# A change to a kernel

A Trainium2 kernel in raw Bass. Each change is traced through the code before it is run; then its result is given, and at the end why.

## The inputs

From the reference program:

~~~python
D_MODEL = 2048
BATCH = 1
SEQ = 512
DEPTH = 2
CHUNK = 64
HEAD_DIM = 64
D_MIX = D_MODEL
A_HEADS = (D_MIX // 2) // HEAD_DIM
A_WIDTH = A_HEADS * HEAD_DIM
A_LEFT_CHUNKS = 8
A_BAND = (A_LEFT_CHUNKS + 1) * CHUNK
MAX_REL_DIST = 128
B_HEADS = (D_MIX - A_WIDTH) // HEAD_DIM
B_WIDTH = B_HEADS * HEAD_DIM
B_KV_HEADS = max(1, B_HEADS // 8)
B_KV_WIDTH = B_KV_HEADS * HEAD_DIM
B_WINDOW = 128
B_BAND_CHUNKS = max(1, B_WINDOW // CHUNK)
B_BAND = B_BAND_CHUNKS * CHUNK
ROPE_THETA = 10000.0
EPS = 1e-6
NEG = -1e30
COL_SIZES = [A_WIDTH, A_WIDTH, A_WIDTH, A_WIDTH, B_WIDTH, B_KV_WIDTH, B_KV_WIDTH, B_WIDTH]
D_IN = sum(COL_SIZES)
SPLITS = [int(v) for v in np.cumsum(COL_SIZES)[:-1]]
kernel_name = "hybrid_chunked_relbias_swa_sink_gated"
_drawn_inputs = setup_inputs
def setup_inputs(seed: int = 0) -> dict:
    key = jax.random.key(seed)
    ks = jax.random.split(key, 8)
    x = jax.random.normal(ks[0], (BATCH, SEQ, D_MODEL), jnp.float32)
    norm_g = 1.0 + 0.02 * jax.random.normal(ks[1], (DEPTH, D_MODEL), jnp.float32)
    w_in = jax.random.normal(ks[2], (DEPTH, D_MODEL, D_IN), jnp.float32) * (D_MODEL ** -0.5)
    a_rel_bias = 0.1 * jax.random.normal(ks[3], (DEPTH, A_HEADS, 2 * MAX_REL_DIST + 1), jnp.float32)
    b_sinks = 0.5 * jax.random.normal(ks[4], (DEPTH, B_HEADS), jnp.float32)
    w_out = jax.random.normal(ks[5], (DEPTH, D_MIX, D_MODEL), jnp.float32) * (D_MIX ** -0.5)
    final_norm_g = 1.0 + 0.02 * jax.random.normal(ks[6], (D_MODEL,), jnp.float32)
    return {"x": x, "norm_g": norm_g, "w_in": w_in, "a_rel_bias": a_rel_bias,
            "b_sinks": b_sinks, "w_out": w_out, "final_norm_g": final_norm_g}
def setup_inputs(seed=0):
    import zlib
    import numpy as np
    out = dict(_drawn_inputs(seed))
    spreads = {}
    factors = {'norm_g': 8.0, 'a_rel_bias': 8.0, 'b_sinks': 8.0, 'final_norm_g': 2.79}
    for name, (base, spread) in spreads.items():
        noise = np.random.default_rng([zlib.crc32(name.encode()), seed]).standard_normal(out[name].shape)
        drawn = base * np.exp(spread * noise) if base else spread * noise
        out[name] = __import__('jax').numpy.asarray(drawn.astype(out[name].dtype))
    for name, factor in factors.items():
        out[name] = (out[name] * factor).astype(out[name].dtype)
    return out
~~~

## The kernel

This version passes the check below. Parts that the changes do not touch are left out, as marked.

~~~python
from contextlib import ExitStack
import numpy as np
import concourse.bass as bass
from concourse import mybir
F32 = mybir.dt.float32
F32R = mybir.dt.float32r
ALU = mybir.AluOpType
ACT = mybir.ActivationFunctionType
P = 128
SEQ = 512
D_MODEL = 2048
DEPTH = 2
HEAD_DIM = 64
CHUNK = 64
# ... lines 15 to 17 left out
REL = 257
EPS = 1e-6
ROPE_THETA = 10000.0
SCALE = HEAD_DIM ** -0.5
NEG = -1e30
LOWEST = 3.0e38
KT = D_MODEL // P
QT = SEQ // P
PAIRS = A_WIDTH // P
PTS = 4
KC = KT // PTS
A_SLOTS = 4 * PAIRS
IN_TILES = (4 * A_WIDTH + 2 * B_WIDTH + 2 * KV_WIDTH) // P
# ... lines 31 to 34 left out
E_B = 4
E_LAYER = PAIRS * (E_A + E_B)
# ... lines 37 to 47 stand in the diff
        def sb(name, shape, dt=F32):
            return ctx.enter_context(nc.sbuf_tensor(name, shape, dt))
        def bank(name):
            return ctx.enter_context(nc.psum_tensor(name, [P, SEQ], F32))
        def sem(name):
            return ctx.enter_context(nc.semaphore(name))
        act_hi = sb("act_hi", [P, KT, SEQ], F32R)
        act_lo = sb("act_lo", [P, KT, SEQ], F32R)
        xy = sb("xy", [P, KT, SEQ])
        w_raw = sb("w_raw", [P, 2, KT * P])
        w_hi = sb("w_hi", [P, 2, KT * P], F32R)
        w_lo = sb("w_lo", [P, 2, KT * P], F32R)
# ... lines 60 to 64 left out
        pt_hi = sb("pt_hi", [P, PT_COLS], F32R)
# ... lines 66 to 68 left out
        rstd = sb("rstd", [P, SEQ])
# ... lines 70 to 75 left out
        gain_sb = sb("gain_sb", [P, (DEPTH + 1) * KT])
        nsink = sb("nsink", [P, DEPTH * 2 * PAIRS])
        psink = sb("psink", [P, DEPTH * 2 * PAIRS])
# ... lines 79 to 86 left out
        t_q, t_k, t_sw, t_ot, t_gate, t_graw = (temp[:, i, :] for i in range(6))
        t_v = t_q
        res = [t_q, t_k]
        sq = [t_sw, t_ot]
        acc = [t_graw, t_gate]
        ext_sb = temp[0:2 * PAIRS * DEPTH, 0:2, :].rearrange("p a b -> p (a b)")[:, 0:EXT]
        a_v = v_st[:, 0:1024].rearrange("p (t c) -> p t c", t=QT)
        b_v = v_st[:, :].rearrange("p (g t c) -> p g t c", g=2, t=QT)
        ps_proj = [bank("ps_proj0"), bank("ps_proj1")]
        ps_s = [bank("ps_s0"), bank("ps_s1")]
        ps_t = [bank("ps_t0"), bank("ps_t1")]
        ps_o = [bank("ps_o0"), bank("ps_o1")]
        const_in = sem("const_in")
        const_set = sem("const_set")
# ... lines 101 to 107 stand in the diff
        h_hi_done = sem("h_hi_done")
        h_lo_done = sem("h_lo_done")
# ... lines 110 to 117 stand in the diff
        rstd_done = sem("rstd_done")
        tanh_done = sem("tanh_done")
# ... lines 120 to 144 left out
        y_hi_done = sem("y_hi_done")
# ... lines 146 to 149 left out
        out_made = [sem("out_made0"), sem("out_made1")]
        gained = sem("gained")
        carried = sem("carried")
        out_stored = sem("out_stored")
        xT_v = xT.rearrange("(k p) s -> p k s", p=P)
# ... lines 155 to 159 left out
        def pair_a(L, a):
            return L * (2 * PAIRS) + a
# ... lines 162 to 173 left out
        def xy_tile(j):
            if isinstance(j, int):
                return xy[:, j, :]
            return xy[:, bass.ds(j, 1), :].rearrange("p o s -> p (o s)")
        def turned_views(kind, pt, ps, e):
            if kind == "a":
                i = e % QT
                first = pt[:, i * P:(i + 1) * P]
# ... lines 182 to 190 stand in the diff
        def _(sp):
            def prefetch(T, s):
                sp.wait_ge(w_lo_done, T * PTS + (s + 1) * PTS)
                sp.dma_start(w_raw[:, s % 2, :], w_v[bass.ds(T * P + (s + 2) * P, P), :]).then_inc(w_in[s % 2], 16)
            def load_strips(L, a):
                pair = ext[bass.ds((L * PAIRS + a) * 2, 2), :]
                top = bass.AP(tensor=pair.tensor, offset=pair.offset, ap=[[1, 64], [EXT, 2], [1, SEQ]])
                end = bass.AP(tensor=pair.tensor, offset=pair.offset + 64, ap=[[1, 64], [EXT, 2], [1, SEQ - CHUNK]])
                sp.dma_start(strips[0:64, :, :], top).then_inc(strips_in, 16)
                sp.dma_start(strips[64:P, :, 0:SEQ - CHUNK], end).then_inc(strips_in, 16)
            def load_residual(L, j, par):
                sp.dma_start(res[par], xs[bass.ds(L * (KT * P) + j * P, P), :]).then_inc(res_in[par], 16)
            def store_x(L, j):
                sp.wait_ge(x_ready, L * KT + (j + (KT + 1)))
                sp.dma_start(xs[bass.ds(L * (KT * P) + (j + KT) * P, P), :], xy[:, j, :]
                             if isinstance(j, int) else xy[:, bass.ds(j, 1), :].rearrange("p o s -> p (o s)")
# ... lines 207 to 231 stand in the diff
                        prefetch(T + u * 4, s)
                    load_strips(L, u)
                for s in range(4):
                    prefetch(T + A_SLOTS, s)
                with sp.Fori(1, PAIRS) as u:
                    for s in range(2):
                        prefetch(T + (u * 2 + (A_SLOTS + 2)), s)
                sp.wait_ge(q_done, pair_b(L, PAIRS))
                sp.wait_ge(x_stored, L * (16 * OUT_TILES) + 16)
# ... lines 241 to 244 left out
                with sp.Fori(1, OUT_TILES // 2) as o:
                    for s in range(2):
                        store_x(L, o * 2 + (s - 2))
                        load_residual(L, o * 2 + s, s)
                        prefetch(T + (o * 2 + IN_TILES), s)
# ... lines 250 to 256 stand in the diff
        @block.tensor
        def _(pe):
            def product(dst, n, k, start, stop):
                wh = w_hi[:, n % 2, k * P:(k + 1) * P]
                wl = w_lo[:, n % 2, k * P:(k + 1) * P]
# ... lines 262 to 274 stand in the diff
            def wait_bank(T, s):
                pe.wait_ge(proj_free, T + (s - 1))
            def turn_v(v):
                pe.wait_ge(proj_free, v)
                for t in range(QT):
                    mm = pe.transpose(ps_o[0][:, t * P:(t + 1) * P], t_v[:, t * P:(t + 1) * P], eye_sb[:, :])
                mm.then_inc(v_turned, 1)
            def scores_a(g, v, e0, e):
# ... lines 283 to 289 left out
                dst = ps_s[e % 2][:, 0:n]
# ... lines 291 to 312 left out
            def scores_b(g, v, e0, e, kv):
# ... lines 314 to 319 left out
                for i in (2 * j, 2 * j + 1):
# ... lines 321 to 325 left out
                    mm = pe.matmul(dst, qs, k_lo2[:, kv, keys], start=False, stop=True)
                mm.then_inc(s_done, 1)
            def turn_b(e0, e):
# ... lines 329 to 333 left out
                for i in (2 * j, 2 * j + 1):
                    for half in range(2):
# ... lines 336 to 338 left out
                        mm = pe.transpose(ps_t[e % 2][:, c:c + P], probs[:, e % 2, src:src + P], eye_sb[:, :])
                        c += P
                mm.then_inc(turned, 1)
            def values_b(v, e0, h, kv):
                if h == 0:
                    pe.wait_ge(v_done, v + 1)
                pe.wait_ge(pt_done, e0 + (h + 1) * 2)
                for kt in range(QT):
# ... lines 347 to 353 stand in the diff
                if att is None:
                    return
                kind, g, v, e0, kv = att
                if kind == "a":
                    if p in PV_A:
                        values_a(v, e0, PV_A.index(p))
                    if 2 <= p < 2 + E_A:
                        turn_a(e0, p - 2)
                    if p < E_A:
                        scores_a(g, v, e0, p)
                else:
                    if p in PV_B:
                        values_b(v, e0, PV_B.index(p), kv)
                    if 2 <= p < 2 + E_B:
                        turn_b(e0, p - 2)
                    if p < E_B:
                        scores_b(g, v, e0, p, kv)
# ... lines 371 to 379 left out
            def mean_square(L):
                for par in range(2):
                    pe.wait_ge(acc_done[par], L * (KT // 2) + KT // 2)
                pe.matmul(ps_s[0][:, :], ones_sb[:, :], acc[0], start=True, stop=False)
                pe.matmul(ps_s[0][:, :], ones_sb[:, :], acc[1], start=False, stop=True).then_inc(ms_done, 1)
            pe.sem_inc(proj_done, 1)
            pe.wait_ge(const_set, N_SET)
            pe.wait_ge(const_in, 16 * N_CONST)
# ... lines 388 to 398 stand in the diff
                unit(T + A_SLOTS, 4, att_a(L, PAIRS - 1), True)
                unit(T + (A_SLOTS + 4), 2, att_b(L, 0, 0), True)
# ... lines 401 to 403 left out
                    unit(T + (u * 2 + (A_SLOTS + 2)), 2, att_b(L, u - 1, 1), False)
                O = T + IN_TILES
# ... lines 406 to 417 stand in the diff
                    for s in range(2):
                        wait_bank(O + o * 2, s)
                        for pt in range(PTS):
                            project(O + o * 2, s, pt)
            mean_square(DEPTH)
        @block.scalar
# ... lines 424 to 432 stand in the diff
                act.wait_ge(v_turned, v + 1)
                copy(v_st[:, 0:1024].rearrange("p (t r c) -> p t r c", t=QT, c=64)[:, :, 0::3, :],
                     ps_o[0][:, :].rearrange("p (t r c) -> p t r c", t=QT, c=64)).then_inc(v_hi_done, 1)
            def hi_v_b(v):
                act.wait_ge(v_turned, v + 1)
                for kv in range(2):
                    src = ps_o[0][:, :].rearrange("p (t r c) -> p t r c", t=QT, c=64)[:, :, kv, :]
                    copy(b_v[:, kv, :, 0:64], src)
                    last = copy(b_v[:, kv, :, 128:192], src)
                last.then_inc(v_hi_done, 1)
            def hi_q(src_ready, g, reverse):
                src_ready()
                for h in range(2):
                    rows = slice(64 * h, 64 * h + 64)
                    dst = q_st[rows, h, :].rearrange("p (t c) -> p t c", t=QT)
                    src = t_q[rows, :].rearrange("p (t c) -> p t c", t=QT)
                    last = copy(dst, src[:, :, ::-1] if reverse else src, scale=SCALE)
                last.then_inc(q_hi_done, 1)
            def hi_k(src_ready):
                src_ready()
                for h in range(2):
                    for half in range(2):
                        last = copy(k_hi2[64 * half:64 * half + 64, h, :], t_k[64 * h:64 * h + 64, :])
                last.then_inc(k_hi_done, 1)
            def swap(T, s, src):
                act.wait_ge(proj_free, T + (s + 1))
                for r in range(4):
# ... lines 460 to 479 stand in the diff
                for t in range(2):
                    nc.scalar.activation(rows[t], rows[t], ACT.Exp, bias=nmax[:, e % 2, t:t + 1], scale=-1.0,
# ... lines 482 to 487 stand in the diff
                last.then_inc(normed, 1)
            def half_out(g, h):
                act.wait_ge(o_done, g * 2 + (h + 1))
                copy(t_ot[64 * h:64 * h + 64, :], ps_o[h][64 - 64 * h:128 - 64 * h, :]).then_inc(o_half, 1)
# ... lines 492 to 500 stand in the diff
                    half_out(g, pv.index(p))
# ... lines 502 to 511 stand in the diff
                nc.scalar.activation(sq[par], xy_tile(j), ACT.Square).then_inc(sq_done, 1)
            def unit(T, L, slots, att, last, nxt):
# ... lines 514 to 520 stand in the diff
                            hi_v_b(att[2])
# ... lines 522 to 528 stand in the diff
                    if p == 8:
                        hi_q(lambda: act.wait_ge(proj_free, T + 2), g, True)
                    if p == 13:
                        hi_k(lambda: act.wait_ge(proj_free, T + 3))
                if kind == "b0":
                    if p == 8:
                        swap(T, 1, t_q)
                    if p == 10:
                        hi_q(lambda: act.wait_ge(rope_done, L * ROPES + 1), g, False)
                    if p == 12:
                        swap(T, 2, t_k)
                    if p == 14:
                        hi_k(lambda: act.wait_ge(rope_done, L * ROPES + 2))
                if kind == "b":
                    if p == 4:
                        swap(T, 0, t_q)
                    if p == 6:
                        hi_q(lambda: act.wait_ge(rope_done, v), g, False)
            def root(L):
                act.wait_ge(ms_done, L + 1)
                nc.scalar.activation(rstd[:, :], ps_s[0][:, :], ACT.Sqrt, scale=1.0 / D_MODEL,
# ... lines 550 to 560 stand in the diff
            with act.Fori(0, DEPTH) as L:
                T = tile0(L)
                act.wait_ge(proj_done, T + 1)
                for k in range(KT):
                    act.wait_ge(x_ready, L * KT + (k + 1))
                    nc.scalar.activation(act_hi[:, k, :], xy[:, k, :], ACT.Copy,
                                         scale=gain_sb[:, bass.ds(L * KT + k, 1)]).then_inc(h_hi_done, 1)
# ... lines 568 to 577 stand in the diff
                unit(T + (A_SLOTS + 4), L, 2, att_b(L, 0, 0), "vb", ("b", pair_b(L, 1), L * ROPES + 3))
# ... lines 579 to 584 left out
                O = T + IN_TILES
                att = att_b(L, PAIRS - 1, 1)
                def hi_y(k):
                    if k == 0:
                        act.wait_ge(proj_done, O + 1)
# ... lines 590 to 611 stand in the diff
                        for pt in range(PTS):
                            split_w(O + o * 2, s + 1, pt)
                            if pt == 0:
                                square(L, o * 2 + (s - 1), o + (s - 1), 1 - s)
# ... lines 616 to 622 stand in the diff
        def _(dve):
            def low(dst, src, hi, scale=None):
                if scale is None:
                    return nc.vector.tensor_tensor(dst, src, hi, ALU.subtract)
                return nc.vector.scalar_tensor_tensor(out=dst, in0=src, scalar=scale, in1=hi, op0=ALU.mult,
                                                      op1=ALU.subtract)
            def split_w(T, s, c):
# ... lines 630 to 638 stand in the diff
                for h in range(2):
                    own, other = slice(64 * h, 64 * h + 64), slice(64 - 64 * h, 128 - 64 * h)
                    dst = q_st[other, h, :].rearrange("p (t c) -> p t c", t=QT)
                    hi = q_st[own, h, :].bitcast(F32).rearrange("p (t c) -> p t c", t=QT)
                    src = t_q[own, :].rearrange("p (t c) -> p t c", t=QT)
                    last = low(dst, src[:, :, ::-1] if reverse else src, hi, SCALE)
                last.then_inc(q_done, 1)
            def lo_k(v):
                dve.wait_ge(k_hi_done, v + 1)
                for h in range(2):
                    own = slice(64 * h, 64 * h + 64)
                    for half in range(2):
                        last = low(k_lo2[64 * half:64 * half + 64, h, :], t_k[own, :], k_hi2[own, h, :].bitcast(F32))
# ... lines 652 to 710 left out
            def gated(g, tile):
                dve.wait_ge(o_sum, g * 2 + 2)
                dve.wait_ge(gate_done, g + 1)
                nc.vector.tensor_tensor(xy_tile(tile), xy_tile(tile), t_gate, ALU.mult).then_inc(y_done, 1)
            def gate(g):
                dve.wait_ge(tanh_done, g + 1)
                nc.vector.scalar_tensor_tensor(out=t_gate, in0=t_gate, scalar=1.0, in1=t_graw, op0=ALU.add,
                                               op1=ALU.mult).then_inc(gate_done, 1)
            def take_sinks(L, b):
                col = (L * PAIRS + b) * 2
# ... lines 721 to 729 stand in the diff
                    take_sinks(L, ab)
                if p < steps:
                    if kind == "a":
                        bias_a(v, L * PAIRS + ab, e0, p)
                    else:
                        bias_b(e0, p)
                if p in pv:
                    h = pv.index(p)
                    sum_halves(g, h, tile)
                    if h == 1:
# ... lines 740 to 751 stand in the diff
                        lo_q(g, True)
                    if p == 12:
                        take(T, 2, t_k)
                    if p == 13:
                        lo_k(v)
                if kind == "b0":
                    if p == 8:
                        take(T, 1, t_q)
                    if p == 10:
                        lo_q(g, False)
                    if p == 12:
                        take(T, 2, t_k)
                    if p == 14:
                        lo_k(v)
                if kind == "b":
                    if p == 4:
                        take(T, 0, t_q)
                    if p == 6:
                        lo_q(g, False)
            def unit(T, L, slots, att, ab, tile, last, nxt):
                for s in range(slots):
                    for pt in range(PTS):
# ... lines 774 to 780 stand in the diff
                            if last == "vb":
# ... lines 782 to 788 stand in the diff
                nc.vector.tensor_tensor(xy_tile(j), ps_proj[par][:, :], res[par], ALU.add
                                        ).then_inc(x_ready, 1)
                dve.wait_ge(x_ready, L * KT + (KT + 1 + j))
                dve.sem_inc(proj_free, 1)
            def sum_odd(L, j, half):
                dve.wait_ge(sq_done, L * KT + (j + 1))
                if isinstance(half, int) and half == 0:
                    nc.vector.tensor_copy(acc[1], sq[1]).then_inc(acc_done[1], 1)
                else:
                    dve.wait_ge(acc_done[1], L * (KT // 2) + half)
                    nc.vector.tensor_tensor(acc[1], acc[1], sq[1], ALU.add).then_inc(acc_done[1], 1)
            def invert_root(L):
                dve.wait_ge(sqrt_done, L + 1)
                nc.vector.reciprocal(rstd[:, :], rstd[:, :]).then_inc(rstd_done, 1)
                dve.wait_ge(rstd_done, L + 1)
            nc.vector.memset(ones_sb[:, :], 1.0).then_inc(const_set, 1)
            nc.vector.memset(eps_sb[:, :], EPS).then_inc(const_set, 1)
            nc.vector.memset(mask_b[0:64, 0:128], 0.0).then_inc(const_set, 1)
            nc.vector.memset(mask_b[64:P, 64:192], 0.0).then_inc(const_set, 1)
# ... lines 808 to 822 stand in the diff
                T = tile0(L)
                for k in range(KT):
                    dve.wait_ge(h_hi_done, L * KT + (k + 1))
                    low(act_lo[:, k, :], xy[:, k, :], act_hi[:, k, :].bitcast(F32),
                        gain_sb[:, bass.ds(L * KT + k, 1)]).then_inc(h_lo_done, 1)
# ... lines 828 to 837 stand in the diff
                    unit(T + u * 4, L, 4, att_a(L, u - 1), u - 1, u - 1, "va", ("a", pair_a(L, u), L * V_LAYER + u))
                unit(T + A_SLOTS, L, 4, att_a(L, PAIRS - 1), PAIRS - 1, PAIRS - 1, "va",
                     ("b0", pair_b(L, 0), L * V_LAYER + PAIRS))
# ... lines 841 to 849 left out
                O = T + IN_TILES
                att = att_b(L, PAIRS - 1, 1)
                def lo_y(k):
# ... lines 853 to 876 stand in the diff
                        for s in range(2):
                            for pt in range(PTS):
                                if pt == 0:
                                    residual(L, o * 2 + (s - 1), o + (s - 1), 1 - s, O + (o * 2 + (s - 1)))
# ... lines 881 to 888 left out
                residual(L, OUT_TILES - 1, OUT_TILES // 2 - 1, 1, O + (OUT_TILES - 1))
# ... lines 890 to 896 stand in the diff
        @block.gpsimd
        def _(pool):
            def sum_even(L, j, half):
                pool.wait_ge(sq_done, L * KT + (j + 1))
                if isinstance(half, int) and half == 0:
                    carry_wait(pool)
                    nc.gpsimd.tensor_copy(acc[0], sq[0]).then_inc(acc_done[0], 1)
                else:
                    pool.wait_ge(acc_done[0], L * (KT // 2) + half)
                    nc.gpsimd.tensor_tensor(acc[0], acc[0], sq[0], ALU.add).then_inc(acc_done[0], 1)
            def rope(T, s, src, r):
                pool.wait_ge(swapped, r + 1)
                nc.gpsimd.tensor_tensor(src, src, cos_sb[:, :], ALU.mult).then_inc(rope_cos, 1)
                nc.gpsimd.tensor_tensor(t_sw, t_sw, sin_sb[:, :], ALU.mult).then_inc(rope_cos, 1)
# ... lines 911 to 917 stand in the diff
                rope(None, None, t_k, L * ROPES + 1)
                pool.wait_ge(turned, step_b(L, 0))
                carry_wait(pool)
                for c in (0, 256):
                    last = nc.gpsimd.memset(probs[:, :, c:c + CHUNK], 0.0)
                last.then_inc(pads_zero, 1)
                with pool.Fori(1, PAIRS) as b:
                    rope(None, None, t_q, L * ROPES + (b + 1))
                for k in range(0, KT, 2):
                    pool.wait_ge(y_hi_done, L * KT + (k + 1))
                    nc.gpsimd.tensor_tensor(act_lo[:, k, :], xy[:, k, :], act_hi[:, k, :].bitcast(F32),
                                            ALU.subtract).then_inc(y_lo_done[0], 1)
                sum_even(L + 1, 0, 0)
# ... lines 931 to 938 stand in the diff
    inv = f32(1.0) / (f32(ROPE_THETA) ** (np.arange(0, HEAD_DIM, 2, dtype=f32) / f32(HEAD_DIM)))
    ang = np.arange(SEQ, dtype=f32)[None, :] * inv[:, None]
# ... lines 941 to 965 left out
    gains = np.concatenate([np.asarray(inputs["norm_g"]), np.asarray(inputs["final_norm_g"])[None]])
# ... lines 967 to 981 left out
    ext = nc.dram_tensor("ext", (DEPTH * 2 * PAIRS, EXT), F32, kind="Internal").ap()
    xs = nc.dram_tensor("xs", ((DEPTH + 1) * D_MODEL, SEQ), F32, kind="Internal").ap()
# ... lines 984 to 987 left out
~~~

## The check

Each version is built for the chip and then run in the instruction-level simulator with its race detector on. The run must end, and the outputs must be finite and agree with the reference within bounds. A version can fail by a data race, a semaphore race, a deadlock, NaN or inf, wrong values, a read of memory that it has not written, or a refusal by the build. The simulator fills memory that was never written with NaN and refuses most reads of bytes that still belong to an earlier tile. The race detector takes semaphore waits and drains, with what follows from them, as order. Queue order serves between TensorE's matmuls and transposes, except in the row-tile case below; on another engine it does not order a compute instruction's write after an earlier compute instruction's read, whatever the distance. It also counts as data races, when nothing orders them, two engines on one PSUM bank and 32-partition quadrant, reads included; two matmuls from different row tiles of one tiling mode into one bank and quadrant; and two Pool instructions in which different Q7 cores both read or both write the same 16 partitions, the cores being counted from each operand's start partition. A wait on an engine's compute instruction covers its earlier compute instructions. Most reads of SBUF or PSUM bytes last written under another tensor's name are refused, padding included.

## Change 1, to the kernel above

~~~diff
--- before.py
+++ after.py
@@ -37,11 +37,15 @@
 V_LAYER = PAIRS + 1
 ROPES = PAIRS + 1
 PV_A = (6, 11)
-PV_B = (4, 7)
-N_SET = 8
+PV_B = (5, 7)
+N_SET = 7
+X_DMAS = 8
+POOL_OUT = [2, 5, 8, 11, 14]
+VECTOR_OUT = [k for k in range(KT) if k not in POOL_OUT]
 EXT = 640
 PT_STEP = 384
-PT_COLS = 3 * PT_STEP + SEQ
+PT_B = 896
+PT_COLS = 2 * PT_B
 N_CONST = 6
 def trunk(nc, xT, w, rb, sinks, gains, cos, sin, eye, flip, ext, xs, out):
     with ExitStack() as ctx:
@@ -101,7 +105,7 @@
         rb_in = sem("rb_in")
         ext_made = sem("ext_made")
         ext_out = sem("ext_out")
-        x_in = [sem(f"x_in{c}") for c in range(PTS)]
+        x_in = [sem(f"x_in{c}") for c in range(X_DMAS)]
         w_in = [sem("w_in0"), sem("w_in1")]
         x_ready = sem("x_ready")
         x_stored = sem("x_stored")
@@ -110,8 +114,11 @@
         w_hi_done = sem("w_hi_done")
         w_lo_done = sem("w_lo_done")
         proj_done = sem("proj_done")
+        part_done = sem("part_done")
         proj_free = sem("proj_free")
         sq_done = sem("sq_done")
+        sq_even_done = sem("sq_even_done")
+        nsink_set = sem("nsink_set")
         acc_done = [sem("acc_done0"), sem("acc_done1")]
         ms_done = sem("ms_done")
         sqrt_done = sem("sqrt_done")
@@ -182,9 +189,10 @@
                 dst = bass.AP(tensor=first.tensor, offset=first.offset,
                               ap=[list(first.ap[0]), [PT_STEP, i + 1], [1, P]])
                 return dst, ps[:, 0:(i + 1) * P].rearrange("p (k c) -> p k c", c=P)
+            first = e // 2 * PT_B
             if e % 2 == 0:
-                return pt[:, 0:384], ps[:, 0:384]
-            return pt[:, 384:896], ps[:, :]
+                return pt[:, first:first + 384], ps[:, 0:384]
+            return pt[:, first + 384:first + PT_B], ps[:, :]
         def carry_wait(eng):
             eng.sem_inc(carried, 1)
         @block.sync
@@ -207,25 +215,23 @@
                              ).then_inc(x_stored, 16)
             sp.dma_start(w_raw[:, 0, :], w[0]).then_inc(w_in[0], 16)
             sp.dma_start(gain_sb[:, :], gains).then_inc(const_in, 16)
-            for c in range(PTS):
-                sp.dma_start(xy[:, c * KC:(c + 1) * KC, :], xT_v[:, c * KC:(c + 1) * KC, :]).then_inc(x_in[c], 16)
+            n = KT // X_DMAS
+            for c in range(X_DMAS):
+                sp.dma_start(xy[:, c * n:(c + 1) * n, :], xT_v[:, c * n:(c + 1) * n, :]).then_inc(x_in[c], 16)
             sp.dma_start(w_raw[:, 1, :], w[1]).then_inc(w_in[1], 16)
+            sp.dma_start(ext_sb[:, EXT - REL:EXT], rb).then_inc(rb_in, 16)
+            sink_rows = bass.AP(tensor=sinks.tensor, offset=sinks.offset, ap=[[0, P], [1, DEPTH * 2 * PAIRS]])
+            sp.dma_start(psink[:, :], sink_rows).then_inc(const_in, 16)
             for dst, src in ((cos_sb, cos), (sin_sb, sin), (eye_sb, eye), (flip_sb, flip)):
                 sp.dma_start(dst[:, :], src).then_inc(const_in, 16)
-            sink_rows = bass.AP(tensor=sinks.tensor, offset=sinks.offset, ap=[[0, P], [1, DEPTH * 2 * PAIRS]])
-            sp.dma_start(psink[:, :], sink_rows).then_inc(const_in, 16)
-            sp.dma_start(ext_sb[:, EXT - REL:EXT], rb).then_inc(rb_in, 16)
-            for c in range(PTS):
+            for c in range(X_DMAS):
                 sp.wait_ge(x_in[c], 16)
-                sp.sem_inc(x_ready, KC)
-            sp.wait_ge(ext_made, 1)
-            sp.dma_start(ext, ext_sb[:, :]).then_inc(ext_out, 16)
-            sp.dma_start(xs[0:D_MODEL, :], xT).then_inc(x_stored, 16)
-            sp.wait_ge(ext_out, 16)
+                sp.sem_inc(x_ready, n)
             with sp.Fori(0, DEPTH) as L:
                 T = tile0(L)
                 for s in range(4):
                     prefetch(T, s)
+                sp.wait_ge(ext_out, 16)
                 load_strips(L, 0)
                 with sp.Fori(1, PAIRS) as u:
                     for s in range(4):
@@ -250,7 +256,10 @@
                 for s in range(2):
                     store_x(L, OUT_TILES - 2 + s)
             for k in range(KT):
-                sp.wait_ge(out_made[k % 2], k // 2 + 1)
+                if k in POOL_OUT:
+                    sp.wait_ge(out_made[1], POOL_OUT.index(k) + 1)
+                else:
+                    sp.wait_ge(out_made[0], VECTOR_OUT.index(k) + 1)
                 sp.dma_start(out[k * P:(k + 1) * P, :], xy[:, k, :]).then_inc(out_stored, 16)
             sp.wait_ge(out_stored, 16 * KT)
             sp.wait_ge(x_stored, 16 + DEPTH * 16 * OUT_TILES)
@@ -262,13 +271,13 @@
                 pe.matmul(dst, wh, act_hi[:, k, :], start=start, stop=False)
                 pe.matmul(dst, wh, act_lo[:, k, :], start=False, stop=False)
                 return pe.matmul(dst, wl, act_hi[:, k, :], start=False, stop=stop)
-            def project(T, s, pt, ks=None, ready=None, end=True):
-                ps = ps_proj[s % 2]
+            def project(T, s, pt, ks=None, ready=None, ps=None):
+                ps = ps_proj[s % 2] if ps is None else ps
                 pe.wait_ge(w_lo_done, T * PTS + (s * PTS + pt + 1))
                 for k in (range(pt * KC, (pt + 1) * KC) if ks is None else ks):
                     if ready is not None:
                         ready(k)
-                    last = end and k == KT - 1
+                    last = k == KT - 1
                     mm = product(ps[:, :], s, k, k == 0, last)
                     if last:
                         mm.then_inc(proj_done, 1)
@@ -347,7 +356,7 @@
                     n = min(256, SEQ - kt * P)
                     for part in (pt_hi, pt_lo):
                         mm = pe.matmul(ps_o[h][:, kt * P:kt * P + n], b_v[:, kv, kt, h * 64:h * 64 + P],
-                                       part[:, kt * 256:kt * 256 + n], start=(kt == 0 and part is pt_hi),
+                                       part[:, h * PT_B + kt * 256:h * PT_B + kt * 256 + n], start=(kt == 0 and part is pt_hi),
                                        stop=(kt == QT - 1 and part is pt_lo), skip_group_check=True)
                 mm.then_inc(o_done, 1)
             def attend(att, p):
@@ -388,11 +397,12 @@
             with pe.Fori(0, DEPTH) as L:
                 T = tile0(L)
                 for s in range(4):
-                    if s >= 2:
+                    if s == 3:
                         wait_bank(T, s)
                     for pt in range(PTS):
-                        project(T, s, pt, ready=(lambda k: pe.wait_ge(h_lo_done, L * KT + (k + 1))) if s == 0 else None)
-                    if s == 0:
+                        project(T, s, pt, ready=(lambda k: pe.wait_ge(h_lo_done, L * KT + (k + 1))) if s == 0 else None,
+                                ps=ps_o[0] if s == 2 else None)
+                    if s == 1:
                         mean_square(L)
                 with pe.Fori(1, PAIRS) as u:
                     unit(T + u * 4, 4, att_a(L, u - 1), True)
@@ -406,12 +416,25 @@
                 last_att = att_b(L, PAIRS - 1, 1)
                 def y_ready(k):
                     pe.wait_ge(y_lo_done[k % 2], L * (KT // 2) + (k // 2 + 1))
-                for s in range(2):
-                    wait_bank(O, s)
-                    for pt in range(PTS):
-                        attend(last_att, s * PTS + pt)
-                        project(O, s, pt, ks=[k for k in range(pt * KC, (pt + 1) * KC) if k < KT - 1],
-                                ready=y_ready if s == 0 else None)
+                wait_bank(O, 0)
+                for pt in range(PTS):
+                    attend(last_att, pt)
+                    for k in range(pt % 2 * 8, min(pt % 2 * 8 + 8, KT - 1)):
+                        dst, wh, wl = ps_proj[0][:, :], w_hi[:, 0, k * P:(k + 1) * P], w_lo[:, 0, k * P:(k + 1) * P]
+                        if pt < 2:
+                            if k % KC == 0:
+                                pe.wait_ge(w_lo_done, O * PTS + (k // KC + 1))
+                            pe.wait_ge(y_hi_done, L * KT + (k + 1))
+                            pe.matmul(dst, wh, act_hi[:, k, :], start=k == 0, stop=False)
+                            pe.matmul(dst, wl, act_hi[:, k, :], start=False, stop=False)
+                        else:
+                            y_ready(k)
+                            mm = pe.matmul(dst, wh, act_lo[:, k, :], start=False, stop=False)
+                mm.then_inc(part_done, 1)
+                wait_bank(O, 1)
+                for pt in range(PTS):
+                    attend(last_att, PTS + pt)
+                    project(O, 1, pt, ks=[k for k in range(pt * KC, (pt + 1) * KC) if k < KT - 1])
                 for s in range(2):
                     project(O, s, PTS - 1, ks=[KT - 1], ready=y_ready if s == 0 else None)
                 with pe.Fori(1, OUT_TILES // 2) as o:
@@ -424,9 +447,12 @@
         def _(act):
             def copy(dst, src, scale=1.0):
                 return nc.scalar.activation(dst, src, ACT.Copy, scale=scale)
-            def split_w(T, s, c):
+            def split_w(T, s, c, part=None):
                 if c == 0:
                     act.wait_ge(w_in[s % 2], T * 8 + ((s - s % 2) * 8 + 16))
+                if part is not None and c == 0:
+                    act.wait_ge(part_done, part + 1)
+                if c == (0 if part is None else PTS - 1):
                     act.wait_ge(proj_done, T + s)
                 copy(w_hi[:, s % 2, chunk(c)], w_raw[:, s % 2, chunk(c)]).then_inc(w_hi_done, 1)
             def hi_v_a(v):
@@ -460,20 +486,21 @@
                     last = copy(t_sw[32 * r:32 * r + 32, :], src[32 * (r ^ 1):32 * (r ^ 1) + 32, :])
                 last.then_inc(swapped, 1)
             def hi_p(kind, g, e0, e):
-                if e == (QT if kind == "a" else 2):
+                if kind == "a" and e == QT:
                     act.wait_ge(o_done, g * 2 + 1)
                 act.wait_ge(turned, e0 + (e + 1))
                 dst, src = turned_views(kind, pt_hi[:, :], ps_t[e % 2], e)
                 copy(dst, src).then_inc(pt_hi_done, 1)
-            def softmax_a(e0, e):
+            def softmax_a(e0, e, other):
                 n = (e % QT + 1) * P
                 row = probs[:, e % 2, 0:n]
                 act.wait_ge(biased, e0 + (e + 1))
                 nc.scalar.activation(row, row, ACT.Exp, bias=nmax[:, e % 2, 0:1], scale=-1.0,
                                      accum_out=psum_e[:, e % 2, 0:1]).then_inc(exp_done, 1)
+                other()
                 act.wait_ge(rden_done, e0 + (e + 1))
                 copy(row, row, scale=rden[:, e % 2, 0:1]).then_inc(normed, 1)
-            def softmax_b(e0, e):
+            def softmax_b(e0, e, other):
                 h, j = divmod(e, 2)
                 act.wait_ge(biased, e0 + (e + 1))
                 rows = [probs[:, e % 2, t * 256 + (P if 2 * j + t == 0 else CHUNK):t * 256 + 256] for t in range(2)]
@@ -482,6 +509,7 @@
                                          accum_out=psum_e[:, e % 2, t:t + 1])
                 nc.scalar.activation(sink_e[:, e % 2, :], nmax[:, e % 2, :], ACT.Exp,
                                      bias=psink_now[:, h:h + 1]).then_inc(exp_done, 1)
+                other()
                 act.wait_ge(rden_done, e0 + (e + 1))
                 for t in range(2):
                     last = copy(rows[t], rows[t], scale=rden[:, e % 2, t:t + 1])
@@ -492,9 +520,7 @@
             def gate(T, s, g):
                 act.wait_ge(proj_free, T + (s + 1))
                 nc.scalar.activation(t_gate, t_graw, ACT.Tanh).then_inc(tanh_done, 1)
-            def attend(att, p):
-                if att is None:
-                    return
+            def attend(att, p, other=lambda: None):
                 kind, g, v, e0, kv = att
                 steps, pv = (E_A, PV_A) if kind == "a" else (E_B, PV_B)
                 if p in pv:
@@ -502,10 +528,9 @@
                 if 2 <= p < 2 + steps:
                     hi_p(kind, g, e0, p - 2)
                 if p < steps:
-                    if kind == "a":
-                        softmax_a(e0, p)
-                    else:
-                        softmax_b(e0, p)
+                    (softmax_a if kind == "a" else softmax_b)(e0, p, other)
+                else:
+                    other()
             def square(L, j, half, par):
                 act.wait_ge(x_ready, (L + 1) * KT + (j + 1))
                 act.wait_ge(acc_done[par], (L + 1) * (KT // 2) + half)
@@ -514,7 +539,7 @@
                 for s in range(slots):
                     for pt in range(PTS):
                         p = s * PTS + pt
-                        attend(att, p)
+                        attend(att, p, lambda: split_w(T, s + 1, pt))
                         if p == 1 and last == "va":
                             hi_v_a(att[2])
                         if p == 1 and last == "vb":
@@ -522,7 +547,6 @@
                         if p == 1 and att is not None:
                             gate(T, -4 if att[0] == "a" or last == "vb" else -1, att[1])
                         duties(T, L, p, nxt)
-                        split_w(T, s + 1, pt)
             def duties(T, L, p, nxt):
                 kind, g, v = nxt
                 if kind == "a":
@@ -550,11 +574,6 @@
                                      bias=eps_sb[:, 0:1]).then_inc(sqrt_done, 1)
             act.wait_ge(const_set, N_SET)
             act.wait_ge(const_in, 16)
-            for j in range(KT):
-                act.wait_ge(x_in[j // KC], 16)
-                if j >= 2:
-                    act.wait_ge(acc_done[j % 2], j // 2)
-                nc.scalar.activation(sq[j % 2], xy[:, j, :], ACT.Square).then_inc(sq_done, 1)
             act.wait_ge(w_in[0], 16)
             for c in range(PTS):
                 copy(w_hi[:, 0, chunk(c)], w_raw[:, 0, chunk(c)]).then_inc(w_hi_done, 1)
@@ -568,10 +587,16 @@
                 for s in range(4):
                     for pt in range(PTS):
                         p = s * PTS + pt
-                        if p == PTS:
+                        if p == 2 * PTS:
                             root(L)
                         duties(T, L, p, ("a", pair_a(L, 0), None))
                         split_w(T, s + 1, pt)
+                    if s == 0:
+                        with act.If(L < 1):
+                            for j in range(1, KT, 2):
+                                if j >= 3:
+                                    act.wait_ge(acc_done[1], j // 2)
+                                nc.scalar.activation(sq[1], xy[:, j, :], ACT.Square).then_inc(sq_done, 2)
                 with act.Fori(1, PAIRS) as u:
                     unit(T + u * 4, L, 4, att_a(L, u - 1), "va", ("a", pair_a(L, u), None))
                 unit(T + A_SLOTS, L, 4, att_a(L, PAIRS - 1), "va", ("b0", pair_b(L, 0), None))
@@ -590,22 +615,23 @@
                     if k in (0, KT - 1):
                         act.wait_ge(y_done, pair_b(L, PAIRS - 1) + (1 if k == KT - 1 else 0))
                     copy(act_hi[:, k, :], xy[:, k, :]).then_inc(y_hi_done, 1)
-                for k in range(KC):
+                for k in range(8):
                     hi_y(k)
-                for s in range(2):
-                    for pt in range(PTS):
-                        p = s * PTS + pt
-                        attend(att, p)
-                        if p == 1:
-                            gate(O, -1, att[1])
-                        if p < PTS - 1:
-                            for k in range((p + 1) * KC, min((p + 2) * KC, KT - 1)):
-                                hi_y(k)
-                        if s == 0:
-                            split_w(O, 1, pt)
+                for p in range(2 * PTS):
+                    if p < PTS:
+                        other = (lambda: None) if p == 0 else (lambda: split_w(O, 1, p - 1))
+                    else:
+                        other = (lambda: None) if p == PTS else (lambda: split_w(O, 2, p - PTS - 1, L))
+                    attend(att, p, other)
+                    if p == 0:
+                        for k in range(8, KT - 1):
+                            hi_y(k)
+                    if p == 1:
+                        gate(O, -1, att[1])
+                    if p == PTS - 1:
+                        split_w(O, 1, PTS - 1)
                 hi_y(KT - 1)
-                for c in range(PTS):
-                    split_w(O, 2, c)
+                split_w(O, 2, PTS - 1, L)
                 square(L, 0, 0, 0)
                 with act.Fori(1, OUT_TILES // 2) as o:
                     for s in range(2):
@@ -616,7 +642,7 @@
                 square(L, OUT_TILES - 1, OUT_TILES // 2 - 1, 1)
             root(DEPTH)
             act.wait_ge(x_stored, 16 + DEPTH * 16 * OUT_TILES)
-            for k in range(1, KT, 2):
+            for k in POOL_OUT:
                 nc.scalar.activation(xy[:, k, :], xy[:, k, :], ACT.Copy,
                                      scale=gain_sb[:, DEPTH * KT + k:DEPTH * KT + k + 1]).then_inc(gained, 1)
         @block.vector
@@ -630,9 +656,9 @@
                 dve.wait_ge(w_hi_done, T * PTS + (s * PTS + c + 1))
                 low(w_lo[:, s % 2, chunk(c)], w_raw[:, s % 2, chunk(c)],
                     w_hi[:, s % 2, chunk(c)].bitcast(F32)).then_inc(w_lo_done, 1)
-            def take(T, s, dst, scale=1.0):
+            def take(T, s, dst, scale=1.0, ps=None):
                 dve.wait_ge(proj_done, T + (s + 2))
-                nc.vector.scalar_tensor_tensor(out=dst, in0=ps_proj[s % 2][:, :], scalar=scale, in1=rstd[:, :],
+                nc.vector.scalar_tensor_tensor(out=dst, in0=(ps or ps_proj[s % 2])[:, :], scalar=scale, in1=rstd[:, :],
                                                op0=ALU.mult, op1=ALU.mult).then_inc(proj_free, 1)
             def lo_q(g, reverse):
                 dve.wait_ge(q_hi_done, g + 1)
@@ -721,9 +747,7 @@
                 nc.vector.tensor_copy(nsink_now[:, :], nsink[:, bass.ds(col, 2)]).then_inc(sink_copied, 1)
                 nc.vector.tensor_copy(psink_now[:, :], psink[:, bass.ds(col, 2)]).then_inc(sink_copied, 1)
                 dve.wait_ge(sink_copied, col + 2)
-            def attend(att, p, L, ab, tile):
-                if att is None:
-                    return
+            def attend(att, p, L, ab, tile, other=lambda: None):
                 kind, g, v, e0, kv = att
                 steps, pv = (E_A, PV_A) if kind == "a" else (E_B, PV_B)
                 if kind == "b" and p == 0:
@@ -740,12 +764,20 @@
                         gated(g, tile)
                 if 2 <= p < 2 + steps:
                     lo_p(kind, e0, p - 2)
+                other()
                 if p < steps:
                     invert(kind, e0, p, (L * PAIRS + ab) * E_B)
             def duties(T, L, p, nxt):
                 kind, g, v = nxt
                 if p == PTS and kind in ("a", "b0"):
                     take(T, 0, t_graw, 0.5)
+                if kind == "a_first":
+                    if p == 8:
+                        dve.wait_ge(ext_out, 16)
+                        take(T, 0, t_graw, 0.5)
+                    if p == 12:
+                        take(T, 2, t_k, ps=ps_o[0])
+                    kind = "a" if p != 12 else None
                 if kind == "a":
                     if p == 8:
                         take(T, 1, t_q)
@@ -774,7 +806,7 @@
                         p = s * PTS + pt
                         if p == 0:
                             take(T, -1, t_v if last in ("va", "vb") else t_graw, 1.0 if last in ("va", "vb") else 0.5)
-                        attend(att, p, L, ab, tile)
+                        attend(att, p, L, ab, tile, lambda: split_w(T, s + 1, pt))
                         if p == 1:
                             if last == "va":
                                 lo_v_a(att[2])
@@ -782,7 +814,6 @@
                                 lo_v_b(att[2])
                             gate(att[1])
                         duties(T, L, p, nxt)
-                        split_w(T, s + 1, pt)
             def residual(L, j, half, par, n):
                 dve.wait_ge(proj_done, n + 2)
                 dve.wait_ge(res_in[par], (L * (OUT_TILES // 2) + half) * 16 + 16)
@@ -808,15 +839,6 @@
             nc.vector.memset(mask_b[0:64, 128:192], NEG).then_inc(const_set, 1)
             nc.vector.memset(mask_b[64:P, 0:64], NEG).then_inc(const_set, 1)
             nc.vector.memset(strips[64:P, :, SEQ - CHUNK:SEQ], NEG).then_inc(const_set, 1)
-            dve.wait_ge(rb_in, 16)
-            far = bass.AP(tensor=ext_sb.tensor, offset=ext_sb.offset + (EXT - REL),
-                          ap=[list(ext_sb.ap[0]), [0, EXT - REL]])
-            nc.vector.tensor_copy(ext_sb[:, 0:EXT - REL], far).then_inc(ext_made, 1)
-            dve.wait_ge(const_in, 16 * N_CONST)
-            nc.vector.tensor_scalar(nsink[:, :], psink[:, :], -1.0, None, ALU.mult).then_inc(const_set, 1)
-            dve.wait_ge(const_set, N_SET)
-            for j in range(1, KT, 2):
-                sum_odd(0, j, j // 2)
             for c in range(PTS):
                 split_w(0, 0, c)
             with dve.Fori(0, DEPTH) as L:
@@ -828,10 +850,21 @@
                 for s in range(4):
                     for pt in range(PTS):
                         p = s * PTS + pt
-                        if p == PTS:
+                        if p == 2 * PTS:
                             invert_root(L)
-                        duties(T, L, p, ("a", pair_a(L, 0), L * V_LAYER))
+                        duties(T, L, p, ("a_first", pair_a(L, 0), L * V_LAYER))
                         split_w(T, s + 1, pt)
+                    if s == 0:
+                        with dve.If(L < 1):
+                            dve.wait_ge(rb_in, 16)
+                            far = bass.AP(tensor=ext_sb.tensor, offset=ext_sb.offset + (EXT - REL),
+                                          ap=[list(ext_sb.ap[0]), [0, EXT - REL]])
+                            nc.vector.tensor_copy(ext_sb[:, 0:EXT - REL], far).then_inc(ext_made, 1)
+                            dve.wait_ge(const_in, 16 * N_CONST)
+                            nc.vector.tensor_scalar(nsink[:, :], psink[:, :], -1.0, None, ALU.mult).then_inc(nsink_set, 1)
+                            dve.wait_ge(nsink_set, 1)
+                            for j in range(1, KT, 2):
+                                sum_odd(0, j, j // 2)
                 dve.wait_ge(x_stored, L * (16 * OUT_TILES) + 16)
                 carry_wait(dve)
                 with dve.Fori(1, PAIRS) as u:
@@ -853,24 +886,25 @@
                     if k % 2:
                         dve.wait_ge(y_hi_done, L * KT + (k + 1))
                         low(act_lo[:, k, :], xy[:, k, :], act_hi[:, k, :].bitcast(F32)).then_inc(y_lo_done[1], 1)
-                for s in range(2):
-                    for pt in range(PTS):
-                        p = s * PTS + pt
-                        if p == 0:
-                            take(O, -1, t_graw, 0.5)
-                            for k in range(KC):
-                                lo_y(k)
-                        attend(att, p, L, PAIRS - 1, 2 * PAIRS - 1)
-                        if p == 1:
-                            gate(att[1])
-                        if p < PTS - 1:
-                            for k in range((p + 1) * KC, min((p + 2) * KC, KT - 1)):
-                                lo_y(k)
-                        if s == 0:
-                            split_w(O, 1, pt)
+                for p in range(2 * PTS):
+                    if p == 0:
+                        take(O, -1, t_graw, 0.5)
+                    if p < PTS:
+                        other = (lambda: None) if p == 0 else (lambda: split_w(O, 1, p - 1))
+                    else:
+                        other = (lambda: None) if p == PTS else (lambda: split_w(O, 2, p - PTS - 1))
+                    attend(att, p, L, PAIRS - 1, 2 * PAIRS - 1, other)
+                    if p == 0:
+                        for k in range(8):
+                            lo_y(k)
+                    if p == 1:
+                        gate(att[1])
+                        for k in range(8, KT - 1):
+                            lo_y(k)
+                    if p == PTS - 1:
+                        split_w(O, 1, PTS - 1)
                 lo_y(KT - 1)
-                for c in range(PTS):
-                    split_w(O, 2, c)
+                split_w(O, 2, PTS - 1)
                 residual(L, 0, 0, 0, O)
                 for first in (True, False):
                     def body(o):
@@ -890,7 +924,7 @@
                 sum_odd(L + 1, OUT_TILES - 1, OUT_TILES // 2 - 1)
             invert_root(DEPTH)
             dve.wait_ge(x_stored, 16 + DEPTH * 16 * OUT_TILES)
-            for k in range(0, KT, 2):
+            for k in VECTOR_OUT:
                 nc.vector.scalar_tensor_tensor(out=xy[:, k, :], in0=xy[:, k, :],
                                                scalar=gain_sb[:, DEPTH * KT + k:DEPTH * KT + k + 1], in1=rstd[:, :],
                                                op0=ALU.mult, op1=ALU.mult).then_inc(out_made[0], 1)
@@ -911,7 +945,21 @@
                 pool.wait_ge(rope_cos, r * 2 + 2)
                 nc.gpsimd.tensor_tensor(src, src, t_sw, ALU.add).then_inc(rope_done, 1)
             for j in range(0, KT, 2):
-                sum_even(0, j, j // 2)
+                pool.wait_ge(x_in[j * X_DMAS // KT], 16)
+                dst = acc[0] if j == 0 else sq[0]
+                if j >= 4:
+                    pool.wait_ge(acc_done[0], j // 2)
+                last = nc.gpsimd.tensor_tensor(dst, xy[:, j, :], xy[:, j, :], ALU.mult)
+                if j == 0:
+                    last.then_inc(acc_done[0], 1)
+                else:
+                    last.then_inc(sq_even_done, 1)
+                    pool.wait_ge(sq_even_done, j // 2)
+                    pool.wait_ge(acc_done[0], j // 2)
+                    nc.gpsimd.tensor_tensor(acc[0], acc[0], sq[0], ALU.add).then_inc(acc_done[0], 1)
+            pool.wait_ge(ext_made, 1)
+            pool.dma_start(ext, ext_sb[:, :]).then_inc(ext_out, 16)
+            pool.dma_start(xs[0:D_MODEL, :], xT).then_inc(x_stored, 16)
             pool.wait_ge(const_in, 16 * N_CONST)
             with pool.Fori(0, DEPTH) as L:
                 rope(None, None, t_q, L * ROPES)
@@ -931,8 +979,8 @@
                 with pool.Fori(1, OUT_TILES // 2) as o:
                     sum_even(L + 1, o * 2, o)
             pool.wait_ge(rstd_done, DEPTH + 1)
-            for k in range(1, KT, 2):
-                pool.wait_ge(gained, k // 2 + 1)
+            for i, k in enumerate(POOL_OUT):
+                pool.wait_ge(gained, i + 1)
                 nc.gpsimd.tensor_tensor(xy[:, k, :], xy[:, k, :], rstd[:, :], ALU.mult).then_inc(out_made[1], 1)
 def tables():
     f32 = np.float32
~~~

### Trace

1. Hunks in order.
- Constants: PV_B=(5,7), N_SET=7, eight x_in semaphores, POOL_OUT/VECTOR_OUT, PT_B=896, PT_COLS=1792.
- Semaphores: part_done, sq_even_done and nsink_set are new.
- turned_views and values_b: each head half gets its own 896-column region.
- SP: x arrives in eight DMAs; the ext and xs stores move to Pool; SP waits ext_out before strips.
- Tensor: slot 2 of a layer goes to ps_o[0]; mean_square runs after slot 1; the first output slot is split into partial products.
- Scalar: split_w takes a part argument, softmax gets an `other` callback, odd squares sit in an If, hi_y is regrouped.
- Vector: take has a ps argument, a_first is new, ext/nsink/odd sums sit in an If, lo_y is regrouped.
- Pool: even squares, the two DMAs, and the final tiles 2, 5, 8, 11, 14.

2. Do the constants count out? Vector increments const_set for ones, eps, four mask_b memsets and strips: 7. The old eighth was nsink, now nsink_set, with a wait of 1. The removed `dve.wait_ge(const_set, N_SET)` ordered Vector's memsets against its own later reads. Scalar still waits const_set 7 before any w_hi_done, and Vector waits w_hi_done in split_w(0,0,c), so the order carries over.

3. x loading: n=2, so x_in[c] covers tiles 2c and 2c+1. SP adds 2 to x_ready per piece, 16 in all. Scalar waits x_ready k+1. Pool waits x_in[j*8//16]=x_in[j//2], which is the right piece for j=0, 8 and 14.

4. Even squares on Pool. j=0 writes acc[0], acc_done[0]=1. j=2 writes sq[0], waits sq_even_done 1 and acc_done 1, then adds, giving 2. j=4 waits acc_done 2 before overwriting sq[0]. j=14 ends at 8. Read-after-write and write-after-read each have a wait. square(0,0,0,0) later expects 8, which matches.

5. Odd squares: Scalar increments sq_done by 2, so j=1 gives 2 and j=15 gives 16; sum_odd waits j+1. j=3 waits acc_done[1]≥1 before reusing sq[1]. The total of 16 is the base for L=1. Both Ifs run only for L=0, on both engines.

6. Could start-up deadlock? Slot 1 needs split_w(T,1), done before the Ifs. mean_square then needs acc_done 8 and 8, produced without SP strips. Vector's If waits rb_in and const_in 96, all DMAs issued by SP before any of its waits. Pool waits ext_made from that If. SP's prefetch for s=3 needs slot 3 split, which Vector does from p=8 after ext_out, raised by Pool. No cycle.

7. temp aliases. ext_sb is t_q/t_k; the first write to t_q is take(T,1) at p=8, after `dve.wait_ge(ext_out, 16)`. t_graw is acc[0]; its take follows invert_root, which follows sqrt_done and ms_done, so the sums have been read. Pool's DMA reads rb bytes covered through rb_in and ext_made. SP reads ext after ext_out.

8. Slot 2 in ps_o[0]. take(T,2,ps=ps_o[0]) waits proj_done T+4, which with the initial 1 means slot 2 complete. Slot 3 reuses ps_proj[1] and waits proj_free T+2, after takes 0 and 1 at p=8. Slot 4 waits T+3, after take 2. turn_v writes ps_o[0] only after a later proj_free. At L=1 the old ps_o[0] readers precede y_done and the residuals. In a_first, p=4 does not match the first test and p=12 sets kind None, so no take is doubled or lost.

9. pt regions. For "a" the furthest column is 3*384+512=1664, inside 1792. For "b", e=0,1 fill 0..895 and e=2,3 fill 896..1791; values_b reads h*896+kt*256+n, at most 896+768+128=1792. The e==2 o_done wait is gone. Are older reads finished? Scalar's half_out for h=1 waits both o_done counts of the previous attention before this unit's hi_p, and lo_p, whose body is left out, takes no g and works from hi data. values_b at p=5 needs two turned steps, issued at p=2,3.

10. The `other` order. Scalar p=8: split_w(T,3,0) waits slot 1, which needs proj_free T, given by take(T,-1) at p=0. At p=12 slot 2 needs T+1, given at p=4. Vector's `other` waits w_hi_done, which Scalar raises after exp and before rden, so Vector can then invert. No loop.

11. Output slot 0. pt 0 does hi and lo weights on act_hi for k 0..7, pt 1 for k 8..14, pt 2 and 3 add act_lo for the same ranges; k=15 comes whole through project. Only k=0 has start. Scalar supplies hi_y 0..7 before p=0 and 8..14 after it. Vector supplies odd lows 1..7 after p=0 and 9..13 after p=1, and Pool the even ones. Tensor needs lows 8..14 at pt 3, whose attend comes after score steps 0..2; nothing waits backwards.

12. Early split of slot O+2. Chunks 0..2 hold k 0..11, finished at part_done L+1, raised on the last pt 3 matmul (TensorE matmuls complete in program order, as the Trainium skill's TensorE page states). Chunk 3 waits proj_done O+2, which needs k=15. w_lo follows w_hi_done. Scalar reaches chunk 0 at p=5, after Tensor can raise part_done. SP's prefetch around here has left-out lines 241 to 244, not guessed at. The lambdas capturing p are called in the same trip.

13. Final tiles: POOL_OUT has 5 and VECTOR_OUT 11; SP's index waits match the increments. x_stored now takes a Pool DMA first and SP ones after SP waits for 16, so no early wait is met by another increment. Reads of xy by squares end before sqrt_done.

14. Space: PT grows by 128 columns in two tensors, 1 KiB per partition; the total cannot be formed from the printed lines. PSUM stays at eight banks. Pool operands are all SBUF.

15. No fault follows from the printed lines. The riskiest new access is the overwrite of w_hi slot 0 before the first output slot ends, closed by `act.wait_ge(part_done, part + 1)` and the proj_done wait at chunk 3. Residual risk lies in the left-out SP lines, in space, and in x_stored being shared by two DMA issuers. The forecast is a pass.

Verdict before the run: it passes the check (chance of passing: 80 in 100).

### Result

The version failed with a semaphore race.

~~~text
SemaphoreRace: Activation (I-2587) waits for semaphore $100 const_in >= 16, which can be met by SP (I-53) (incremented it to 16) and also by SP (I-65) (incremented it to 48): on hardware the wait may pass after either.
~~~

## Trying a fix

The message names `act.wait_ge(const_in, 16)`: SP's I-53 brings `const_in` to 16, I-65 to 48. By SP's program order the first is the `gain_sb` load and the third, after `psink`, is `cos_sb`. These DMAs may complete in any order, so a count of 16 does not prove that `gain_sb` landed. Before the change, Scalar's wait for `const_set` 8 hid this: Vector raised the eighth count only after `const_in` 96. Moving that count to `nsink_set` and setting `N_SET = 7` removed that order; step 2 of the trace recounted only the memsets. A repair must let Scalar identify the gain load. A separate `gain_in` does so without holding Scalar for the other constants. Five loads then remain on `const_in`, so `N_CONST` becomes 5 for the full-count waits on Tensor, Vector and Pool.

~~~diff
--- before.py
+++ after.py
@@ -47,5 +47,5 @@
 PT_B = 896
 PT_COLS = 2 * PT_B
-N_CONST = 6
+N_CONST = 5
 def trunk(nc, xT, w, rb, sinks, gains, cos, sin, eye, flip, ext, xs, out):
     with ExitStack() as ctx:
@@ -102,4 +102,5 @@
         ps_o = [bank("ps_o0"), bank("ps_o1")]
         const_in = sem("const_in")
+        gain_in = sem("gain_in")
         const_set = sem("const_set")
         rb_in = sem("rb_in")
@@ -215,5 +216,5 @@
                              ).then_inc(x_stored, 16)
             sp.dma_start(w_raw[:, 0, :], w[0]).then_inc(w_in[0], 16)
-            sp.dma_start(gain_sb[:, :], gains).then_inc(const_in, 16)
+            sp.dma_start(gain_sb[:, :], gains).then_inc(gain_in, 16)
             n = KT // X_DMAS
             for c in range(X_DMAS):
@@ -574,5 +575,5 @@
                                      bias=eps_sb[:, 0:1]).then_inc(sqrt_done, 1)
             act.wait_ge(const_set, N_SET)
-            act.wait_ge(const_in, 16)
+            act.wait_ge(gain_in, 16)
             act.wait_ge(w_in[0], 16)
             for c in range(PTS):
~~~

Only the gain load raises `gain_in`, so its wait has one possible source. The remaining `psink`, `cos_sb`, `sin_sb`, `eye_sb` and `flip_sb` loads give 80, exactly `16 * N_CONST`. Vector's gain reads follow Scalar through `h_hi_done`. One semaphore is added and no tile space. The remaining risk is a second ordering fault hidden by this early stop, especially around the rearranged output slot or left-out lines, but the printed waits there appear to close. Chance of passing: 77 in 100.

The patched version stopped with an error in the simulator.

~~~text
RuntimeError: Attempt to update semaphore #117 x_stored but it's being used by a software dma
~~~

### A second try, on top of the first

The run no longer reports `const_in`; that fault is gone, and one that it hid now shows. The message says that an update of `x_stored` was attempted while a software DMA uses it. Pool's `pool.dma_start(xs[0:D_MODEL, :], xT)` is that software DMA and supplies the first 16. `store_x` then adds 16 per hardware DMA from SP to the same semaphore. Change 1 set this off by moving the `xs` copy from SP to Pool. A repair needs one kind of DMA on `x_stored`, with its base of 16 kept for every wait. Putting this one copy back on SP does both; a second semaphore would move the bases of printed and possibly left-out waits. The `ext` store stays on Pool: only it raises `ext_out`.

~~~diff
--- before.py
+++ after.py
@@ -229,4 +229,5 @@
                 sp.wait_ge(x_in[c], 16)
                 sp.sem_inc(x_ready, n)
+            sp.dma_start(xs[0:D_MODEL, :], xT).then_inc(x_stored, 16)
             with sp.Fori(0, DEPTH) as L:
                 T = tile0(L)
@@ -961,5 +962,4 @@
             pool.wait_ge(ext_made, 1)
             pool.dma_start(ext, ext_sb[:, :]).then_inc(ext_out, 16)
-            pool.dma_start(xs[0:D_MODEL, :], xT).then_inc(x_stored, 16)
             pool.wait_ge(const_in, 16 * N_CONST)
             with pool.Fori(0, DEPTH) as L:
~~~

All updates of `x_stored` come from SP DMAs again, and the total stays 16 plus the tile stores. SP waits for the first 16 before `load_residual` and `store_x`, so a later store cannot satisfy that wait. Issuing the copy before the layer loop adds no wait and uses no tile. `ext_out` remains purely a Pool DMA semaphore. The remaining risk is a later race in the output phase that the stop hid. Chance of passing: 83 in 100.

The patched version passed the check.

The pass shows both faults gone; it does not test the second patch without the first, and the patched version was not run on a chip. Together the two patches cure both faults. `gain_in` gives Scalar a wait that one load alone can meet, without holding it for the other constants. The second patch gives up one part of the change, the `xs` copy on Pool; the `ext` store stays there.

## Why change 1 failed

A wait for part of a total identifies a DMA only if no other DMA in flight can supply the count. The message gives that rule. The Trainium skill's page on DMA bandwidth and descriptors supports it for hardware: with two DMAs in flight on one semaphore, one's engine completions can fill the other's count. On a chip the wait could therefore pass before `gain_sb` has landed (not run). Before the change, `act.wait_ge(const_set, N_SET)` with N_SET 8 protected the lines, since all the loads had arrived before Scalar tested for 16.

The second run gives another rule, which the simulator enforces: a semaphore that a software DMA uses takes no update from elsewhere. The run does not show what a chip would do with such a mix. Before the change SP issued the `xs` copy as well as the tile stores, so `x_stored` had hardware DMAs only.

The trace in hindsight. Step 2 went wrong. It noted "The old eighth was nsink, now nsink_set, with a wait of 1" and asked only whether Vector's memsets stayed ordered against its own later reads. It never asked what Scalar's wait for eight had implied. The closing "the order carries over" is true for the memsets, the only order it speaks of; the order over the DMAs was lost, and the step missed it.

Step 6 counted const_in to 96 for deadlock alone. No step visited the pair `act.wait_ge(const_set, N_SET)` and `act.wait_ge(const_in, 16)`, which the diff prints as context. Listing the six loads that raise `const_in` by 16 beside each wait on the semaphore would have shown it.

The second fault was in sight too. Step 13 noted that `x_stored` takes a Pool DMA first and SP ones after, and asked only whether a wait could be met early. Step 15 named the two issuers as a residual risk and did not ask whether a software DMA and hardware DMAs may share a semaphore. Its "No fault follows from the printed lines" fails on both counts; the patched version mends both on printed lines.

To carry over. When an increment is taken off a semaphore or moved to another, list every engine that waited for the old total and what that increment stood behind. Then recheck any wait for less than the total on a semaphore that several in-flight DMAs share. When a DMA moves to Pool, check that nothing but Pool's DMAs updates its semaphore.
